# A change to a kernel

A Trainium2 kernel in raw Bass. Each change is traced through the code before it is run; then its result is given, and at the end why.

## The inputs

From the reference program:

~~~python
D_MODEL = 1024
BATCH = 1
SEQ = 256
DEPTH = 2
DEC_BATCH = 1
DEC_SEQ = 2048
PAST_LEN = 128
GRID_W = 64
HEAD_DIM = 64
EPS = 1e-6
NEG = -1e30
NA_HEADS = 8
NA_WIN_H = 8
NA_WIN_W = 16
WB_HEADS = 8
WB_KV_HEADS = 2
WB_WINDOW = 128
WB_BLOCK = 128
T5_BUCKETS = 32
T5_MAX_DIST = 128
MLA_HEADS = 16
MLA_Q_RANK = 256
MLA_KV_RANK = 128
MLA_NOPE = 64
MLA_ROPE = 32
MLA_V = 64
ROPE_THETA = 10000.0
MLA_QBLOCK = 128
NA_W = NA_HEADS * HEAD_DIM
WB_QW = WB_HEADS * HEAD_DIM
WB_KVW = WB_KV_HEADS * HEAD_DIM
EVEN_MIX = NA_W + WB_QW
EVEN_IN = 3 * NA_W + WB_QW + 2 * WB_KVW + EVEN_MIX
ODD_MIX = MLA_HEADS * MLA_V
ODD_IN = MLA_Q_RANK + MLA_KV_RANK + MLA_ROPE + ODD_MIX
N_EVEN = (DEPTH + 1) // 2
N_ODD = DEPTH // 2
kernel_name = "hybrid_natten_swa_mla_encoder"
_drawn_inputs = setup_inputs
def setup_inputs(seed: int = 0) -> dict:
    key = jax.random.key(seed)
    ks = jax.random.split(key, 21)
    D = D_MODEL
    def nrm(k, shape, s):
        return jax.random.normal(k, shape, jnp.float32) * s
    return {
        "x_prompt": nrm(ks[0], (BATCH, SEQ, D), 1.0),
        "x_sample": nrm(ks[1], (DEC_BATCH, DEC_SEQ, D), 1.0),
        "c_prompt": nrm(ks[2], (BATCH, D), 1.0),
        "c_sample": nrm(ks[3], (DEC_BATCH, D), 1.0),
        "ada_w": nrm(ks[4], (DEPTH, D, 3 * D), 0.5 * D ** -0.5),
        "ada_b": nrm(ks[5], (DEPTH, 3 * D), 0.02),
        "norm_g": 1.0 + nrm(ks[6], (DEPTH, D), 0.02),
        "t5_bias": nrm(ks[7], (T5_BUCKETS, WB_HEADS), 0.1),
        "ev_w_in": nrm(ks[8], (N_EVEN, D, EVEN_IN), D ** -0.5),
        "na_rpb": nrm(ks[9], (N_EVEN, NA_HEADS, 2 * NA_WIN_H - 1, 2 * NA_WIN_W - 1), 0.1),
        "wb_sink": nrm(ks[10], (N_EVEN, WB_HEADS), 0.5),
        "ev_w_out": nrm(ks[11], (N_EVEN, EVEN_MIX, D), EVEN_MIX ** -0.5),
        "mla_w_in": nrm(ks[12], (N_ODD, D, ODD_IN), D ** -0.5),
        "mla_q_norm": 1.0 + nrm(ks[13], (N_ODD, MLA_Q_RANK), 0.02),
        "mla_w_qb": nrm(ks[14], (N_ODD, MLA_Q_RANK, MLA_HEADS * (MLA_NOPE + MLA_ROPE)), MLA_Q_RANK ** -0.5),
        "mla_kv_norm": 1.0 + nrm(ks[15], (N_ODD, MLA_KV_RANK), 0.02),
        "mla_w_kvb": nrm(ks[16], (N_ODD, MLA_KV_RANK, MLA_HEADS * (MLA_NOPE + MLA_V)), MLA_KV_RANK ** -0.5),
        "mla_w_out": nrm(ks[17], (N_ODD, ODD_MIX, D), ODD_MIX ** -0.5),
        "final_g": 1.0 + nrm(ks[18], (D,), 0.02),
    }
def setup_inputs(seed=0):
    import zlib
    import numpy as np
    out = dict(_drawn_inputs(seed))
    spreads = {}
    factors = {'ada_b': 6.11,
     'norm_g': 8.0,
     't5_bias': 8.0,
     'na_rpb': 8.0,
     'wb_sink': 8.0,
     'mla_q_norm': 8.0,
     'mla_kv_norm': 8.0,
     'final_g': 2.9}
    for name, (base, spread) in spreads.items():
        noise = np.random.default_rng([zlib.crc32(name.encode()), seed]).standard_normal(out[name].shape)
        drawn = base * np.exp(spread * noise) if base else spread * noise
        out[name] = __import__('jax').numpy.asarray(drawn.astype(out[name].dtype))
    for name, factor in factors.items():
        out[name] = (out[name] * factor).astype(out[name].dtype)
    return out
~~~

## The kernel

This version passes the check below. Parts that the changes do not touch are left out, as marked.

~~~python
from contextlib import ExitStack
import numpy as np
import concourse.bass as bass
from concourse import mybir
FP32 = mybir.dt.float32
FP32R = mybir.dt.float32r
ALU = mybir.AluOpType
ACT = mybir.ActivationFunctionType
AX = mybir.AxisListType
P = 128
D = 1024
KT = D // P
SEQ_S, SEQ_P = 2048, 256
TOK = SEQ_S + SEQ_P
NT = TOK // P
NT_S = SEQ_S // P
CH = 512
CHUNKS = [(c, min(CH, TOK - c)) for c in range(0, TOK, CH)]
NCH = len(CHUNKS)
EPS = 1e-6
NEG = -1e30
HD = 64
# ... lines 23 to 29 left out
RELS = 511
PAIRS = 8
# ... lines 32 to 34 left out
QW = 1024
NKT = NT_S
# ... lines 37 to 85 left out
    for lo, hi in ((0, NT_S), (NT_S, NT)):
# ... lines 87 to 94 left out
def setup_stage(nc, a, m):
    PIECES = 6
    RING = 3
    with ExitStack() as ctx:
        sb = lambda n, s: ctx.enter_context(nc.sbuf_tensor(n, s, FP32))
        sem = lambda n: ctx.enter_context(nc.semaphore(n))
        ps = lambda n, s: ctx.enter_context(nc.psum_tensor(n, s, FP32))
# ... lines 102 to 128 left out
        def _(sp):
            for dst, src in smalls:
                sp.dma_start(dst[:], src).then_inc(small_in, 16)
# ... lines 132 to 140 left out
        def _(act):
# ... lines 142 to 152 left out
            src = t5_rel[:, :].rearrange("h (o r) -> h o r", o=1).broadcast_to([8, P, RELS])
# ... lines 154 to 156 left out
        def _(dve):
# ... lines 158 to 170 left out
            for l in range(2):
# ... lines 172 to 182 left out
                for half in range(2):
                    dve.wait_ge(piece_done, PIECES * l + 5 + half)
# ... lines 185 to 190 left out
        def _(pe):
# ... lines 192 to 194 left out
            for n in range(2 * PIECES):
# ... lines 196 to 202 left out
                else:
                    half = piece - 4
# ... lines 205 to 215 left out
def norm_stage(nc, a, m):
    with ExitStack() as ctx:
        sb = lambda n, s: ctx.enter_context(nc.sbuf_tensor(n, s, FP32))
        sem = lambda n: ctx.enter_context(nc.semaphore(n))
# ... lines 220 to 231 left out
        def _(sp):
# ... lines 233 to 237 left out
        def _(act):
# ... lines 239 to 250 left out
        def _(pe):
# ... lines 252 to 259 left out
        def _(dve):
# ... lines 261 to 279 left out
def local_stage(nc, a, m, window):
# ... lines 281 to 286 left out
    UNITS = [(h, *u) for h in range(2) for u in head_units]
# ... lines 288 to 299 left out
    with ExitStack() as ctx:
        sb = lambda n, s: ctx.enter_context(nc.sbuf_tensor(f"{name}_{n}", s, FP32))
        sem = lambda n: ctx.enter_context(nc.semaphore(f"{name}_{n}"))
        ps = lambda n, s: ctx.enter_context(nc.psum_tensor(f"{name}_{n}", s, FP32))
# ... lines 304 to 331 left out
        out_ps = [ps(f"out{i}", [P, CH]) for i in range(2)]
# ... lines 333 to 336 left out
        scores_done, biased_done, neg_done = sem("scores"), sem("biased"), sem("neg")
        exp_done, sum_done, recip_done, probs_done = sem("exp"), sem("sum"), sem("recip"), sem("probs")
        transposed, probsT_done, pv_done = sem("transp"), sem("probsT"), sem("pv")
# ... lines 340 to 356 left out
        def _(sp):
# ... lines 358 to 364 left out
            with sp.Fori(0, ITER) as it:
                for pp in range(PB):
# ... lines 367 to 376 left out
                    if window:
                        sp.wait_ge(exp_done, pair * U * EX + 1)
# ... lines 379 to 395 left out
        def _(pool):
# ... lines 397 to 412 left out
        def _(pe):
            def project(it, pp):
# ... lines 415 to 418 left out
                for e, (kind, c) in enumerate(chunks[pp]):
# ... lines 420 to 426 left out
                    dst = bank[e % 4]
                    if kind == "v":
                        for i in range(n // P):
                            for k in range(KT):
                                last = nc.tensor.matmul(dst[:, i * VW:(i + 1) * VW], m.hT[:, k, c0 + i * P:c0 + (i + 1) * P],
                                                        w_v[:, k], start=(k == 0), stop=(k == KT - 1))
                    else:
                        for k in range(KT):
                            weights = {"q": w_qg[:, 0, k], "k": w_k[:, k], "g": w_qg[:, 1, k]}[kind]
                            last = nc.tensor.matmul(dst[:, 0:n], weights, m.hT[:, k, c0:c0 + n],
                                                    start=(k == 0), stop=(k == KT - 1))
                    last.then_inc(proj_done, 1)
            def attend(it, pp):
# ... lines 440 to 443 left out
                for i in range(U + 3):
                    if i < U:
                        h, t, k0, nk = UNITS[i][:4]
                        if i >= 2:
                            pe.wait_ge(biased_done, base + (i - 1) + 1)
                        rows = slice(h * HD, (h + 1) * HD)
                        for c in range(0, nk * P, CH):
                            n = min(CH, nk * P - c)
                            last = nc.tensor.matmul(score_ps[i % 2][:, c:c + n], qT[rows, t * P:(t + 1) * P],
                                                    kT[rows, k0 * P + c:k0 * P + c + n], start=True, stop=True)
                        last.then_inc(scores_done, 1)
                    u = i - 2
                    if 0 <= u < U:
# ... lines 457 to 459 left out
                        for j in range(UNITS[u][3]):
# ... lines 461 to 464 left out
                    if 0 <= u < U:
                        h, t, k0, nk = UNITS[u][:4]
# ... lines 467 to 470 left out
                        vc = 0 if window else h * HD
                        for j in range(nk):
                            last = nc.tensor.matmul(out_ps[g % 2][h * HD:(h + 1) * HD, (t % 4) * P:(t % 4 + 1) * P],
                                                    v[:, k0 + j, vc:vc + HD], probsT[:, u % 2, j * P:(j + 1) * P],
                                                    start=(j == 0), stop=(j == nk - 1))
                        last.then_inc(pv_done, 1)
            pe.sem_inc(proj_done, 1)
            with pe.Fori(0, ITER) as it:
# ... lines 479 to 482 left out
        def _(act):
            act.sem_inc(exp_done, 1)
            with act.Fori(0, ITER) as it:
                for pp in range(PB):
                    pair = it * PB + pp
                    base = pair * U
                    for e, (kind, c) in enumerate(chunks[pp]):
# ... lines 490 to 492 left out
                        act.wait_ge(proj_done, it * CPB + (sum(map(len, chunks[:pp])) + e + 1) + 1)
                        if kind == "q":
                            nc.scalar.activation(qT[:, c0:c0 + n], bank[e % 4][:, 0:n], ACT.Copy, scale=HD ** -0.5)\
# ... lines 496 to 500 left out
                    for i in range(U + 2):
                        if i < U:
                            n = UNITS[i][3] * P
                            act.wait_ge(neg_done, base + (i + 1))
                            if window:
                                nc.scalar.activation(esink[:, i:i + 1], sink[:, UNITS[i][0]:UNITS[i][0] + 1], ACT.Exp,
                                                     bias=negpeak[:, i:i + 1]).then_inc(exp_done, 1)
                            if i >= 3:
                                act.wait_ge(transposed, base + (i - 2))
                            nc.scalar.activation(probs[:, i % 3, 0:n], biased[:, i % 2, 0:n], ACT.Exp,
                                                 bias=negpeak[:, i:i + 1], accum_out=total[:, i:i + 1])\
                              .then_inc(exp_done, 1)
                        u = i - 2
                        if 0 <= u < U:
                            n = UNITS[u][3] * P
                            act.wait_ge(transposed, base + (u + 1))
                            if u >= 2:
                                act.wait_ge(pv_done, base + (u - 1))
# ... lines 519 to 521 left out
        def _(dve):
            for primed in (biased_done, mixed_done):
                dve.sem_inc(primed, 1)
            with dve.Fori(0, ITER) as it:
                for pp in range(PB):
                    pair = it * PB + pp
                    base = pair * U
                    for e, (kind, c) in enumerate(chunks[pp]):
# ... lines 530 to 532 left out
                        dve.wait_ge(proj_done, it * CPB + (sum(map(len, chunks[:pp])) + e + 1) + 1)
# ... lines 534 to 541 left out
                    for i in range(U + 4):
                        if i < U:
                            h, n = UNITS[i][0], UNITS[i][3] * P
                            dve.wait_ge(scores_done, base + (i + 1))
                            if i >= 2:
                                dve.wait_ge(exp_done, (base + (i - 1)) * EX + 1)
# ... lines 548 to 560 left out
                        if 0 <= u < U:
                            n = UNITS[u][3] * P
                            dve.wait_ge(exp_done, (base + (u + 1)) * EX + 1)
# ... lines 564 to 573 left out
                        if 0 <= u < U and (u + 1 == U or UNITS[u + 1][1] % 4 == 0):
                            h, t = UNITS[u][:2]
                            g = h * NCH + t // 4
                            c0, n = CHUNKS[t // 4]
                            rows = slice(h * HD, (h + 1) * HD)
                            dve.wait_ge(pv_done, base + (u + 1))
                            nc.vector.tensor_tensor(mixed[rows, c0:c0 + n], out_ps[g % 2][rows, 0:n], gT[rows, c0:c0 + n],
                                                    ALU.mult).then_inc(mixed_done, 1)
def output_stage(nc, a, m, layer):
    final = layer == 1
    name = f"o{layer}"
    with ExitStack() as ctx:
        sb = lambda n, s: ctx.enter_context(nc.sbuf_tensor(f"{name}_{n}", s, FP32))
        sem = lambda n: ctx.enter_context(nc.semaphore(f"{name}_{n}"))
        ps = lambda n, s: ctx.enter_context(nc.psum_tensor(f"{name}_{n}", s, FP32))
        w = sb("w", [P, KT, D])
        mix = sb("mix", [P, 2, KT, CH])
        x = sb("x", [P, 2, 4, D])
        gated = sb("gated", [P, D])
        xn = sb("xn", [P, 2, D])
        junk = gated
# ... lines 595 to 597 left out
        out_ps = [ps(f"out{i}", [P, D]) for i in range(2)]
# ... lines 599 to 601 left out
        out_done, gated_done, x_done = sem("out"), sem("gated"), sem("x")
# ... lines 603 to 608 left out
        def _(sp):
# ... lines 610 to 642 left out
        def _(pe):
# ... lines 644 to 651 left out
            for g, (t0, n) in enumerate(GROUP_TILES):
                pe.wait_ge(mix_in[g % 2], 32 * (g // 2 + 1))
                for i in range(n):
                    t = t0 + i
                    if t >= 2:
                        pe.wait_ge(gated_done, t - 1)
                    for half in range(2):
                        for k in range(KT):
                            last = nc.tensor.matmul(out_ps[t % 2][:, half * CH:(half + 1) * CH],
                                                    mix[:, g % 2, k, i * P:(i + 1) * P], w[:, k, half * CH:(half + 1) * CH],
# ... lines 662 to 668 left out
        def _(act):
# ... lines 670 to 679 left out
        def _(dve):
            def modulate(t):
                dve.wait_ge(xT_done, t + 1)
                b = t // NT_S
# ... lines 684 to 688 left out
            for g, (t0, n) in enumerate(GROUP_TILES):
                dve.wait_ge(mix_in[g % 2], 32 * (g // 2 + 1))
                for i in range(n):
# ... lines 692 to 695 left out
                    nc.vector.tensor_tensor(gated[:], out_ps[t % 2][:], m.gate[layer][:, t // NT_S], ALU.mult)\
                      .then_inc(gated_done, 1)
                    dve.wait_ge(gated_done, t + 1)
                    nc.vector.tensor_tensor(x[:, g % 2, i], x[:, g % 2, i], gated[:], ALU.add).then_inc(x_done, 1)
# ... lines 700 to 716 left out
def latent_stage(nc, a, m):
    with ExitStack() as ctx:
        sb = lambda n, s, d=FP32: ctx.enter_context(nc.sbuf_tensor(f"lt_{n}", s, d))
        sem = lambda n: ctx.enter_context(nc.semaphore(f"lt_{n}"))
        ps = lambda n, s: ctx.enter_context(nc.psum_tensor(f"lt_{n}", s, FP32))
# ... lines 722 to 727 left out
        sq = sb("sq", [P, 3, CH])
        rms = sb("rms", [P, 2, CH])
        rstd = sb("rstd", [P, 2, CH])
        turn = sb("turn", [ROPE, 2, CH])
        kr_f = sb("kr_f", [ROPE, CH])
# ... lines 733 to 735 left out
        lat_ps = [ps(f"lat{i}", [P, CH]) for i in range(3)]
        rope_ps = ps("rope_ps", [2 * ROPE, CH])
        ss_ps = [ps(f"ss{i}", [P, CH]) for i in range(2)]
        gate_ps = [ps(f"gate{i}", [P, CH]) for i in range(2)]
# ... lines 740 to 750 left out
        def _(sp):
# ... lines 752 to 754 left out
            for dst, src in ((w_lat, "mla_w_lat"), (w_rope, "mla_w_rope"), (rope, "rope_k"), (gain, "lat_gain")):
                sp.dma_start(dst[:], a[src]).then_inc(w_in, 16)
# ... lines 757 to 761 left out
            with sp.Fori(0, 4) as r:
# ... lines 763 to 773 left out
        def _(pe):
# ... lines 775 to 799 left out
            with pe.Fori(0, 4) as r:
# ... lines 801 to 813 left out
        def _(act):
# ... lines 815 to 827 left out
            with act.Fori(0, 4) as r:
# ... lines 829 to 837 left out
        def _(dve):
            nc.vector.memset(ones[:], 1.0).then_inc(ones_done, 1)
            dve.wait_ge(w_in, 64)
            for c, (c0, n) in enumerate(CHUNKS):
# ... lines 842 to 852 left out
                nc.vector.tensor_tensor(kr_lo[:, c0:c0 + n], kr_f[:, 0:n], kr_hi[:, c0:c0 + n].bitcast(FP32),
                                        ALU.subtract).then_inc(turn_done, 1)
# ... lines 855 to 864 left out
def mla_stage(nc, a, m):
    ROW = MLA_K
    NU = 1 + 2 * NKT
    LAG = 2
    UNITS = [(0, 0)] + [(1 + x, k) for x in range(2) for k in range(NKT)]
    LAST = [0, NKT, 2 * NKT]
    WIDTH = [SEQ_P, QW, QW]
    TOKEN0 = [SEQ_S, 0, QW]
    NG = len(WIDTH)
    RC = 128
    RECIPS = [w // RC for w in WIDTH]
    RBEFORE = [sum(RECIPS[:g]) for g in range(NG + 1)]
    TASKS = [t for c in range(NCH) for t in (("k", c), ("q", c))] + [("v", c) for c in range(NCH)] + [("pp",)]
    FIRST_PEAK = len(TASKS) - 1
    TASKS += [("s", t, c) for t in range(NT_S) for c in range(SEQ_S // CH)] + [("row",)]
    N_TASKS = len(TASKS)
    PROJ = 3 * NCH
    by_act = [1 if t[0] in "kqv" else 0 for t in TASKS]
    by_dve = [3 if t[0] == "q" else 1 for t in TASKS]
# ... lines 884 to 898 stand in the diff
        sb = lambda n, s, d=FP32: ctx.enter_context(nc.sbuf_tensor(f"ml_{n}", s, d))
        sem = lambda n: ctx.enter_context(nc.semaphore(f"ml_{n}"))
        ps = lambda n, s: ctx.enter_context(nc.psum_tensor(f"ml_{n}", s, FP32))
        w_q = sb("w_q", [P, 2, P])
        w_k, w_v = sb("w_k", [P, HD]), sb("w_v", [P, HD])
        rope = sb("rope", [P, TOK])
        q_hi = [sb(f"q_hi{h}", [ROW + 1, TOK], FP32R) for h in range(2)]
        q_lo = [sb(f"q_lo{h}", [ROW + 1, TOK], FP32R) for h in range(2)]
        k_hi = [sb(f"k_hi{h}", [ROW + 1, TOK], FP32R) for h in range(2)]
        k_lo = [sb(f"k_lo{h}", [ROW + 1, TOK], FP32R) for h in range(2)]
        v_hi = sb("v_hi", [P, NT, 2, P], FP32R)
        v_lo = sb("v_lo", [P, NT, 2, HD], FP32R)
        turn = sb("turn", [MLA_K, 2, 2, CH])
        rotated = sb("rotated", [MLA_K, 2, CH])
        peaks = sb("peaks", [P, 4 * NT_S + 2])
        negpeak = sb("negpeak", [P, NT])
        peak_rows = sb("peak_rows", [NT, P], FP32R)
        p_hi = sb("p_hi", [P, 3, QW], FP32R)
        p_lo = sb("p_lo", [P, 3, QW], FP32R)
        p_f = sb("p_f", [P, 2, QW])
        summed = [sb("summed_p", [P, SEQ_P]), sb("summed", [P, QW])]
        out, gate = sb("out", [HD, QW]), sb("gate", [HD, QW])
        scores = [ps(f"scores{i}", [P, QW]) for i in range(2)]
        out_ps = ps("out_ps", [P, QW])
        aux = [ps(f"aux{i}", [P, CH]) for i in range(2)]
        names = ("w_in rope_in kr_in const prep_mm prep_act prep_dve turned rot rot_hi rot_lo neg rows "
                 "scores exp lo_pool lo_vec pv copied recip out gated gate_in stored started waited")
        S = {n: sem(n) for n in names.split()}
        (w_in, rope_in, kr_in, const_done, prep_mm, prep_act, prep_dve, turned, rot_done, rot_hi, rot_lo, neg_done,
         rows_read, scores_done, exp_done, lo_pool, lo_vec, pv_done, copied, recip_done, out_done, gated_done,
         gate_in, stored, started, waited) = S.values()
# ... lines 930 to 936 stand in the diff
            if n < 0:
                H, n = H - 1, n + NU
            if POOL_LO[n]:
                eng.wait_ge(lo_pool, H * pool_to[-1] + (pool_to[n] + POOL0))
            else:
                eng.wait_ge(lo_vec, H * vec_to[-1] + (vec_to[n] + VEC0))
        @block.sync
        def _(sp):
            sp.sem_inc(started, 1)
            sp.sem_inc(stored, STORED0)
            sp.dma_start(rope[HD:P], a["rope_q"]).then_inc(rope_in, 16)
            for h in range(2):
                sp.dma_start(k_hi[h][HD:MLA_K].bitcast(FP32), m.kr_dram[0]).then_inc(kr_in, 16)
                sp.dma_start(k_lo[h][HD:MLA_K].bitcast(FP32), m.kr_dram[1]).then_inc(kr_in, 16)
            def weights(H):
                sp.wait_ge(started, 1)
                sp.wait_ge(prep_mm, (H - 1) * N_TASKS + (PROJ + MM0))
                for dst, src in ((w_q, "mla_w_q"), (w_k, "mla_w_k"), (w_v, "mla_w_v")):
                    sp.dma_start(dst[:], a[src][H]).then_inc(w_in, 16)
            def rows(H, s):
                sp.wait_ge(rows_read, H + 1)
                sp.dma_start(q_hi[s][ROW:ROW + 1, 0:SEQ_S].bitcast(FP32), peak_rows[0:NT_S].bitcast(FP32))\
                  .then_inc(row_in[s], 16)
                sp.dma_start(q_hi[s][ROW:ROW + 1, SEQ_S:TOK].bitcast(FP32), peak_rows[NT_S:NT].bitcast(FP32))\
                  .then_inc(row_in[s], 16)
            def head(j, s, prepare):
                H = j * 2 + s
                for g in range(NG):
                    w, t0 = WIDTH[g], TOKEN0[g]
# ... lines 966 to 985 stand in the diff
        @block.gpsimd
        def _(pool):
            pool.sem_inc(gated_done, GATED0)
            pool.sem_inc(rot_done, ROT0)
            pool.sem_inc(lo_pool, POOL0)
            last = []
            def turnover():
                for done, value in last:
                    pool.wait_ge(done, value)
            def rotate_sum(H, c):
                turnover()
# ... lines 997 to 999 left out
                nc.gpsimd.tensor_tensor(rotated[HD:MLA_K, c % 2, 0:n], turn[HD:MLA_K, c % 2, 0, 0:n],
                                        turn[HD:MLA_K, c % 2, 1, 0:n], ALU.add).then_inc(rot_done, 1)
                last[:] = [(rot_done, H * NCH + (c + 1 + ROT0))]
            def rotate_lo(H, s, c):
# ... lines 1004 to 1007 left out
                nc.gpsimd.tensor_tensor(q_lo[s][HD:MLA_K, c0:c0 + n], rotated[HD:MLA_K, c % 2, 0:n],
                                        q_hi[s][HD:MLA_K, c0:c0 + n].bitcast(FP32), ALU.subtract).then_inc(rot_lo, 1)
                last[:] = [(rot_lo, H * NCH + (c + 1))]
            def prepare(H, s):
                for kind, *c in TASKS[0:PROJ]:
                    if kind == "q":
                        rotate_sum(H, c[0])
                        rotate_lo(H, s, c[0])
            def gated(H, g):
                w = WIDTH[g]
                turnover()
                pool.wait_ge(gate_in, H * (16 * NG) + 16 * (g + 1))
# ... lines 1020 to 1028 stand in the diff
                        w = CH if n == 0 else QW
                        turnover()
                        pool.wait_ge(exp_done, H * (2 * NU) + (2 * n + 2 + EXP0))
                        pool.wait_ge(pv_done, H * NU + (n - 2 + PV0))
                        nc.gpsimd.tensor_tensor(p_lo[:, n % 3, 0:w], p_f[:, (s * NU + n) % 2, 0:w],
                                                p_hi[:, n % 3, 0:w].bitcast(FP32), ALU.subtract).then_inc(lo_pool, 1)
                        last[:] = [(lo_pool, H * pool_to[-1] + (pool_to[n] + POOL0))]
                    if prepared and step < NU:
                        for i in STEP_TASKS[step]:
                            if TASKS[i][0] == "q":
                                rotate_sum(H + 1, TASKS[i][1])
# ... lines 1040 to 1056 stand in the diff
                return nc.tensor.matmul(dst, lhsT, rhs, start=start, stop=stop)
            def task(H, s, i):
                kind, *at = TASKS[i]
                dst = aux[(s + i) % 2]
                if i >= 2:
                    pe.wait_ge(prep_dve, H * D_ALL + (dve_to[i - 2] + DVE0))
                    if by_act[i - 2]:
                        pe.wait_ge(prep_act, H * A_ALL + act_to[i - 2])
                else:
                    pe.wait_ge(prep_dve, H * D_ALL + (i - 1 + DVE0))
                if i == FIRST_PEAK:
                    pe.wait_ge(prep_act, H * A_ALL + act_to[2 * NCH - 1])
                    pe.wait_ge(rot_hi, H * NCH + (NCH + HI0))
                if kind == "k":
                    c0, n = CHUNKS[at[0]]
                    last = mm(dst[0:HD, 0:n], w_k[:], m.kvlat[:, c0:c0 + n], True, True)
                elif kind == "q":
                    c0, n = CHUNKS[at[0]]
                    for r in range(2):
                        last = mm(dst[:, 0:n], w_q[:, r], m.qlat[:, r, c0:c0 + n], r == 0, r == 1)
                elif kind == "v":
                    c0, n = CHUNKS[at[0]]
                    for t in range(n // P):
                        last = mm(dst[:, t * HD:(t + 1) * HD], m.kvlat[:, c0 + t * P:c0 + (t + 1) * P], w_v[:], True, True)
                elif kind == "pp":
                    for t in range(2):
                        last = mm(dst[:, t * SEQ_P:(t + 1) * SEQ_P], q_hi[s][0:MLA_K, SEQ_S + t * P:SEQ_S + (t + 1) * P],
                                  k_hi[s][0:MLA_K, SEQ_S:TOK], True, True)
                elif kind == "s":
                    t, c = at
                    last = mm(dst[:], q_hi[s][0:MLA_K, t * P:(t + 1) * P], k_hi[s][0:MLA_K, c * CH:(c + 1) * CH],
                              True, True)
                else:
# ... lines 1090 to 1142 stand in the diff
            pe.wait_ge(const_done, 7)
# ... lines 1144 to 1153 stand in the diff
            act.sem_inc(exp_done, EXP0)
            act.sem_inc(rot_hi, HI0)
            act.sem_inc(copied, COPY0)
            def task(H, s, i):
                kind, *at = TASKS[i]
                if not by_act[i]:
                    return
                c0, n = CHUNKS[at[0]]
                src = aux[(s + i) % 2]
                act.wait_ge(prep_mm, H * N_TASKS + (i + 1 + MM0))
                if kind == "v":
                    nc.scalar.activation(v_hi[:, c0 // P:(c0 + n) // P, s, 0:HD],
                                         src[:, 0:n // P * HD].rearrange("p (t d) -> p t d", d=HD), ACT.Copy)\
                      .then_inc(prep_act, 1)
                elif kind == "k":
                    nc.scalar.activation(k_hi[s][0:HD, c0:c0 + n], src[0:HD, 0:n], ACT.Copy).then_inc(prep_act, 1)
                else:
                    nc.scalar.activation(q_hi[s][0:HD, c0:c0 + n], src[0:HD, 0:n], ACT.Copy, scale=MLA_SCALE)\
                      .then_inc(prep_act, 1)
            def rotated_hi(H, s, c):
                c0, n = CHUNKS[c]
                act.wait_ge(rot_done, H * NCH + (c + 1 + ROT0))
                nc.scalar.activation(q_hi[s][HD:MLA_K, c0:c0 + n], rotated[HD:MLA_K, c % 2, 0:n], ACT.Copy)\
                  .then_inc(rot_hi, 1)
            def head(j, s, prepared):
                H = j * 2 + s
                for step in range(NU + LAG):
                    n = step
                    if n < NU:
                        w = CH if n == 0 else QW
                        src = scores[(s * NU + n) % 2]
                        act.wait_ge(scores_done, H * NU + (n + 1))
                        act.wait_ge(pv_done, H * NU + (n - 2 + PV0))
                        wait_lo(act, H, n - 2)
                        nc.scalar.activation(p_f[:, (s * NU + n) % 2, 0:w], src[:, 0:w], ACT.Exp).then_inc(exp_done, 1)
                        nc.scalar.activation(p_hi[:, n % 3, 0:w], src[:, 0:w], ACT.Exp).then_inc(exp_done, 1)
                    if prepared:
                        for i in STEP_TASKS[step]:
                            task(H + 1, 1 - s, i)
                        for i in STEP_TASKS[step - 1] if step else []:
                            if TASKS[i][0] == "q":
                                rotated_hi(H + 1, 1 - s, TASKS[i][1])
                    for g in range(NG):
                        if LAST[g] + LAG == step:
                            act.wait_ge(out_done, H * NG + ((-2, 0, 2)[g] + OUT0))
                            act.wait_ge(pv_done, H * NU + (LAST[g] + 1 + PV0))
                            nc.scalar.activation(osum(g)[:, 0:WIDTH[g]], out_ps[:, 0:WIDTH[g]], ACT.Copy)\
                              .then_inc(copied, 1)
            for i in range(PROJ):
# ... lines 1203 to 1212 stand in the diff
            dve.sem_inc(prep_dve, DVE0)
            dve.sem_inc(out_done, OUT0)
            dve.sem_inc(lo_vec, VEC0)
            for h in range(2):
                nc.vector.memset(k_hi[h][ROW:ROW + 1, :].bitcast(FP32), 1.0).then_inc(const_done, 1)
                nc.vector.memset(k_lo[h][ROW:ROW + 1, :].bitcast(FP32), 0.0).then_inc(const_done, 1)
                nc.vector.memset(q_lo[h][ROW:ROW + 1, :].bitcast(FP32), 0.0).then_inc(const_done, 1)
            nc.vector.memset(v_hi[:, :, :, HD:P].bitcast(FP32), 1.0).then_inc(const_done, 1)
            dve.wait_ge(rope_in, 16)
            def task(H, s, i):
                kind, *at = TASKS[i]
                src = aux[(s + i) % 2]
                dve.wait_ge(prep_mm, H * N_TASKS + (i + 1 + MM0))
                if kind in "kqv":
                    c0, n = CHUNKS[at[0]]
                if kind == "q":
                    dve.wait_ge(rot_done, H * NCH + (max(at[0] - 1, 0) + ROT0))
                    for i2, r in enumerate((HD, MLA_K)):
                        nc.vector.tensor_tensor(turn[HD:MLA_K, at[0] % 2, i2, 0:n], src[r:r + ROPE, 0:n],
                                                rope[r:r + ROPE, c0:c0 + n], ALU.mult).then_inc(turned, 1)
                    dve.wait_ge(turned, H * (2 * NCH) + (2 * at[0] + 2))
# ... lines 1234 to 1236 left out
                if kind == "v":
                    dst = slice(c0 // P, (c0 + n) // P)
                    nc.vector.tensor_tensor(v_lo[:, dst, s, 0:HD], src[:, 0:n // P * HD].rearrange("p (t d) -> p t d", d=HD),
                                            v_hi[:, dst, s, 0:HD].bitcast(FP32), ALU.subtract).then_inc(prep_dve, 1)
                elif kind == "k":
                    nc.vector.tensor_tensor(k_lo[s][0:HD, c0:c0 + n], src[0:HD, 0:n],
                                            k_hi[s][0:HD, c0:c0 + n].bitcast(FP32), ALU.subtract).then_inc(prep_dve, 1)
                elif kind == "q":
                    nc.vector.scalar_tensor_tensor(q_lo[s][0:HD, c0:c0 + n], src[0:HD, 0:n], MLA_SCALE,
                                                   q_hi[s][0:HD, c0:c0 + n].bitcast(FP32), ALU.mult, ALU.subtract)\
                      .then_inc(prep_dve, 1)
                elif kind == "pp":
                    nc.vector.reduce_max(peaks[:, 4 * NT_S:4 * NT_S + 2], src[:].rearrange("p (t k) -> p t k", t=2), AX.X)\
                      .then_inc(prep_dve, 1)
                elif kind == "s":
                    col = 4 * at[0] + at[1]
                    nc.vector.reduce_max(peaks[:, col:col + 1], src[:], AX.X).then_inc(prep_dve, 1)
                    if i == N_TASKS - 2:
                        dve.wait_ge(prep_dve, H * D_ALL + (dve_to[i] + DVE0))
                        nc.vector.tensor_reduce(negpeak[:, 0:NT_S], peaks[:, 0:4 * NT_S].rearrange("p (t c) -> p t c", c=4),
                                                AX.X, ALU.max, negate=True).then_inc(neg_done, 1)
                        nc.vector.tensor_scalar(negpeak[:, NT_S:NT], peaks[:, 4 * NT_S:4 * NT_S + 2], -1.0, None, ALU.mult)\
                          .then_inc(neg_done, 1)
                else:
                    nc.vector.tensor_copy(peak_rows[:], src[0:NT, 0:P]).then_inc(prep_dve, 1)
                    dve.wait_ge(prep_dve, H * D_ALL + (D_ALL + DVE0))
                    dve.sem_inc(rows_read, 1)
            def finish(H, g, i):
                if i < RECIPS[g]:
                    if i == 0:
                        dve.wait_ge(copied, H * NG + (g + 1 + COPY0))
                        dve.wait_ge(stored, H * (16 * NG) + (16 * g + STORED0))
                    nc.vector.reciprocal(out[:, i * RC:(i + 1) * RC], osum(g)[HD:P, i * RC:(i + 1) * RC])\
                      .then_inc(recip_done, 1)
                elif i == RECIPS[g]:
# ... lines 1272 to 1301 stand in the diff
        dram = lambda n, s: nc.dram_tensor(n, s, FP32, kind="Internal").ap()
        sb = lambda n, s: ctx.enter_context(nc.sbuf_tensor(n, s, FP32))
        m.na_skew = dram("na_skew", (8 * NA_R * GRID_W, SKEW))
        m.wb_skew = dram("wb_skew", (8 * P, WB_PITCH))
        m.mixT = dram("mixT", (PAIRS, P, TOK))
        m.gateT = dram("gateT", (PAIRS, P, TOK))
        m.kr_dram = dram("kr_dram", (2, ROPE, TOK))
        x1 = dram("x1", (TOK, D))
        m.x1 = groups(x1[0:SEQ_S], x1[SEQ_S:TOK])
        a["x"] = groups(a["x_sample"], a["x_prompt"])
        a["y"] = [a["y_sample"][t * P:(t + 1) * P] for t in range(NT_S)] + \
                 [a["y_prompt"][t * P:(t + 1) * P] for t in range(NT - NT_S)]
# ... lines 1314 to 1333 left out
def groups(sample, prompt):
    views = [sample[g * CH:(g + 1) * CH].rearrange("(t p) d -> p t d", p=P) for g in range(SEQ_S // CH)]
    return views + [prompt.rearrange("(t p) d -> p t d", p=P)]
def layout(i):
# ... lines 1338 to 1340 left out
    ada = i["ada_w"].reshape(2, KT, P, 6, CH).transpose(0, 3, 2, 1, 4)
# ... lines 1342 to 1350 left out
    out = {
        "x_sample": i["x_sample"][0], "x_prompt": i["x_prompt"][0],
        "c_cols": c.reshape(KT, P, 2).transpose(1, 0, 2),
        "ada_w": ada.reshape(12, P, KT, CH),
# ... lines 1355 to 1378 left out
def kernel(**inputs):
# ... lines 1380 to 1385 left out
    a["y_sample"] = nc.dram_tensor("y_sample", (SEQ_S, D), FP32, kind="ExternalOutput").ap()
    a["y_prompt"] = nc.dram_tensor("y_prompt", (SEQ_P, D), FP32, kind="ExternalOutput").ap()
    build(nc, a)
    r = run_bass_kernel_spmd(nc, [{f"in_{k}": v for k, v in arrays.items()}], core_ids=[0]).results[0]
    return r["y_prompt"].reshape(1, SEQ_P, D), r["y_sample"].reshape(1, SEQ_S, D)
~~~

## The check

Each version is built for the chip and then run in the instruction-level simulator with its race detector on. The run must end, and the outputs must be finite and agree with the reference within bounds. A version can fail by a data race, a semaphore race, a deadlock, NaN or inf, wrong values, a read of memory that it has not written, or a refusal by the build. The simulator fills memory that was never written with NaN and refuses most reads of bytes that still belong to an earlier tile.

## Change 1, to the kernel above

~~~diff
--- before.py
+++ after.py
@@ -884,15 +884,18 @@
     act_to = np.cumsum(by_act).tolist()
     dve_to = np.cumsum(by_dve).tolist()
     A_ALL, D_ALL = act_to[-1], dve_to[-1]
-    STEP_TASKS = [[] for _ in range(NU + LAG)]
+    FIRST, LAST_STEP = 1 + (PROJ + 1) // 2, NU - 4
+    POINT_TASKS = [[[] for _ in range(4)] for _ in range(NU + LAG)]
     for i in range(N_TASKS):
         if i < PROJ:
-            step = 3 + i // 2
+            at = 4 * (1 + i // 2) + 1 + 2 * (i % 2)
+        elif i < N_TASKS - 1:
+            at = 4 * FIRST + (i - PROJ) * 4 * (LAST_STEP + 1 - FIRST) // (N_TASKS - 1 - PROJ)
         else:
-            first = 3 + PROJ // 2 + 1
-            step = first + (i - PROJ) * (NU - 2 - first) // (N_TASKS - PROJ)
-        STEP_TASKS[step].append(i)
-    POOL_LO = [n < 3 or n % 3 == 2 for n in range(NU)]
+            at = 4 * (LAST_STEP + 1) + 3
+        POINT_TASKS[at // 4][at % 4].append(i)
+    STEP_TASKS = [sum(points, []) for points in POINT_TASKS]
+    POOL_LO = [n % 2 == 1 for n in range(NU)]
     pool_to = np.cumsum(POOL_LO).tolist()
     vec_to = np.cumsum([not x for x in POOL_LO]).tolist()
     with ExitStack() as ctx:
@@ -930,7 +933,8 @@
         row_in = [sem(f"row_in{h}") for h in range(2)]
         MM0, DVE0, ROT0, HI0, EXP0, PV0, OUT0, COPY0, GATED0, STORED0 = 1, 2, 1, 1, 4, 3, 3, 1, 1, 16
         POOL0, VEC0 = pool_to[-1], vec_to[-1]
-        FINISH = [LAST[g] + LAG + 2 for g in range(NG - 1)]
+        FINISH = [14, LAST[1] + LAG + 3, 2]
+        ORDER = [(FINISH[g], g) for g in (NG - 1, 0, 1)]
         block = ctx.enter_context(nc.Block())
         osum = lambda g: summed[0 if g == 0 else 1]
         def wait_lo(eng, H, n):
@@ -966,20 +970,22 @@
                     sp.wait_ge(started, 1)
                     sp.wait_ge(gated_done, H * NG + (g + GATED0))
                     sp.dma_start(gate[:, 0:w], m.gateT[j, s * HD:(s + 1) * HD, t0:t0 + w]).then_inc(gate_in, 16)
+                    if g == 1 and prepare:
+                        rows(H + 1, 1 - s)
                     sp.wait_ge(started, 1)
                     sp.wait_ge(gated_done, H * NG + (g + 1 + GATED0))
                     sp.dma_start(m.mixT[j, s * HD:(s + 1) * HD, t0:t0 + w], out[:, 0:w]).then_inc(stored, 16)
                     if g == 0 and prepare == "all":
                         weights(H + 2)
-                    if g == 1 and prepare:
-                        rows(H + 1, 1 - s)
             for dst, src in ((w_q, "mla_w_q"), (w_k, "mla_w_k"), (w_v, "mla_w_v")):
                 sp.dma_start(dst[:], a[src][0]).then_inc(w_in, 16)
             weights(1)
             rows(0, 0)
-            with sp.Fori(0, PAIRS - 1) as j:
-                head(j, 0, "all")
+            head(0, 0, "all")
+            with sp.Fori(0, PAIRS - 2) as j:
                 head(j, 1, "all")
+                head(j + 1, 0, "all")
+            head(PAIRS - 2, 1, "all")
             head(PAIRS - 1, 0, "last")
             head(PAIRS - 1, 1, None)
             sp.wait_ge(stored, 16 * NG * 2 * PAIRS + STORED0)
@@ -1020,9 +1026,9 @@
                 pool.wait_ge(out_done, H * NG + (g + 1 + OUT0))
                 nc.gpsimd.tensor_tensor(out[:, 0:w], out[:, 0:w], gate[:, 0:w], ALU.mult).then_inc(gated_done, 1)
                 last[:] = [(gated_done, H * NG + (g + 1 + GATED0))]
-            def head(j, s, prepared):
+            def head(j, s, prepared, first_head=False):
                 H = j * 2 + s
-                last[:] = [(gated_done, H * NG + GATED0)]
+                last[:] = [(lo_pool, H * pool_to[-1] + POOL0)]
                 for step in range(NU + 1):
                     n = step - 1
                     if n >= 0 and POOL_LO[n]:
@@ -1040,17 +1046,20 @@
                         for i in STEP_TASKS[step - 1] if step else []:
                             if TASKS[i][0] == "q":
                                 rotate_lo(H + 1, 1 - s, TASKS[i][1])
-                    for g in range(NG - 1):
-                        if step == FINISH[g] + RECIPS[g] + 2:
-                            gated(H, g)
-                gated(H, NG - 1)
+                    for first, g in ORDER:
+                        if step == first + RECIPS[g] + 2:
+                            if g < NG - 1:
+                                gated(H, g)
+                            elif not first_head:
+                                gated(H - 1, g)
             prepare(0, 0)
             turnover()
+            head(0, 0, True, first_head=True)
             with pool.Fori(0, PAIRS - 1) as j:
-                head(j, 0, True)
                 head(j, 1, True)
-            head(PAIRS - 1, 0, True)
+                head(j + 1, 0, True)
             head(PAIRS - 1, 1, False)
+            gated(2 * PAIRS - 1, NG - 1)
         @block.tensor
         def _(pe):
             def mm(dst, lhsT, rhs, start, stop):
@@ -1090,53 +1099,55 @@
                     pe.wait_ge(neg_done, H * 2 + 2)
                     last = nc.tensor.transpose(dst[0:NT, 0:P], negpeak[:], m.ident[:])
                 last.then_inc(prep_mm, 1)
-            def score(H, s, n):
-                if n == 0:
+            def score(H, s, n, half):
+                if n == 0 and half == 0:
                     pe.wait_ge(prep_act, H * A_ALL + A_ALL)
                     pe.wait_ge(prep_dve, H * D_ALL + (D_ALL + DVE0))
                     pe.wait_ge(rot_lo, H * NCH + NCH)
                 dst = scores[(s * NU + n) % 2]
-                pe.wait_ge(exp_done, H * (2 * NU) + (2 * (n - 1) + EXP0))
+                if half == 0:
+                    pe.wait_ge(exp_done, H * (2 * NU) + (2 * (n - 1) + EXP0))
                 if n == 0:
-                    parts = [(t * SEQ_P, SEQ_P, NT_S + t, SEQ_S) for t in range(2)]
+                    c, w, kt, q0 = half * SEQ_P, SEQ_P, NT_S + half, SEQ_S
                 else:
-                    g, k = UNITS[n]
-                    parts = [(c, CH, k, TOKEN0[g] + c) for c in range(0, QW, CH)]
-                for c, w, kt, q0 in parts:
-                    keys, qs = slice(kt * P, (kt + 1) * P), slice(q0, q0 + w)
-                    mm(dst[:, c:c + w], k_hi[s][:, keys], q_hi[s][:, qs], True, False)
-                    mm(dst[:, c:c + w], k_hi[s][:, keys], q_lo[s][:, qs], False, False)
-                    last = mm(dst[:, c:c + w], k_lo[s][:, keys], q_hi[s][:, qs], False, True)
-                last.then_inc(scores_done, 1)
-            def weigh(H, s, n):
+                    c, w, kt = half * CH, CH, UNITS[n][1]
+                    q0 = TOKEN0[UNITS[n][0]] + c
+                keys, qs = slice(kt * P, (kt + 1) * P), slice(q0, q0 + w)
+                mm(dst[:, c:c + w], k_hi[s][:, keys], q_hi[s][:, qs], True, False)
+                mm(dst[:, c:c + w], k_hi[s][:, keys], q_lo[s][:, qs], False, False)
+                last = mm(dst[:, c:c + w], k_lo[s][:, keys], q_hi[s][:, qs], False, True)
+                if half == 1:
+                    last.then_inc(scores_done, 1)
+            def weigh(H, s, n, half):
                 g, k = UNITS[n]
-                if n == 0 or k == 0:
-                    pe.wait_ge(copied, H * NG + (g + COPY0))
-                pe.wait_ge(exp_done, H * (2 * NU) + (2 * n + 2 + EXP0))
-                wait_lo(pe, H, n)
+                if half == 0:
+                    if n == 0 or k == 0:
+                        pe.wait_ge(copied, H * NG + (g + COPY0))
+                    pe.wait_ge(exp_done, H * (2 * NU) + (2 * n + 2 + EXP0))
+                    wait_lo(pe, H, n)
                 if n == 0:
-                    parts = [(t * SEQ_P, 0, SEQ_P, NT_S + t, t == 0, t == 1) for t in range(2)]
+                    src, c, w, kt, first, last_k = half * SEQ_P, 0, SEQ_P, NT_S + half, half == 0, half == 1
                 else:
-                    parts = [(c, c, CH, k, k == 0, k == NKT - 1) for c in range(0, QW, CH)]
-                for src, c, w, kt, first, last_k in parts:
-                    hi, lo = p_hi[:, n % 3, src:src + w], p_lo[:, n % 3, src:src + w]
-                    mm(out_ps[:, c:c + w], v_hi[:, kt, s], hi, first, False)
-                    mm(out_ps[0:HD, c:c + w], v_lo[:, kt, s], hi, False, False)
-                    last = mm(out_ps[:, c:c + w], v_hi[:, kt, s], lo, False, last_k)
-                last.then_inc(pv_done, 1)
+                    src, c, w, kt, first, last_k = half * CH, half * CH, CH, k, k == 0, k == NKT - 1
+                hi, lo = p_hi[:, n % 3, src:src + w], p_lo[:, n % 3, src:src + w]
+                mm(out_ps[:, c:c + w], v_hi[:, kt, s], hi, first, False)
+                mm(out_ps[0:HD, c:c + w], v_lo[:, kt, s], hi, False, False)
+                last = mm(out_ps[:, c:c + w], v_hi[:, kt, s], lo, False, last_k)
+                if half == 1:
+                    last.then_inc(pv_done, 1)
             def head(j, s, prepared):
                 H = j * 2 + s
                 pe.wait_ge(row_in[s], j * 32 + 32)
                 for step in range(NU + LAG):
-                    if step < NU:
-                        score(H, s, step)
-                    if prepared:
-                        for i in STEP_TASKS[step]:
+                    for point in range(4):
+                        if point < 2 and step < NU:
+                            score(H, s, step, point)
+                        if point >= 2 and step >= LAG:
+                            weigh(H, s, step - LAG, point - 2)
+                        for i in POINT_TASKS[step][point] if prepared else []:
                             if i == 0:
                                 pe.wait_ge(w_in, H * 48 + 96)
                             task(H + 1, 1 - s, i)
-                    if step >= LAG:
-                        weigh(H, s, step - LAG)
             pe.sem_inc(prep_mm, MM0)
             pe.sem_inc(pv_done, PV0)
             pe.wait_ge(kr_in, 64)
@@ -1144,10 +1155,10 @@
             pe.wait_ge(w_in, 48)
             for i in range(N_TASKS):
                 task(0, 0, i)
+            head(0, 0, True)
             with pe.Fori(0, PAIRS - 1) as j:
-                head(j, 0, True)
                 head(j, 1, True)
-            head(PAIRS - 1, 0, True)
+                head(j + 1, 0, True)
             head(PAIRS - 1, 1, False)
         @block.scalar
         def _(act):
@@ -1203,10 +1214,10 @@
                 task(0, 0, i)
                 if TASKS[i][0] == "q":
                     rotated_hi(0, 0, TASKS[i][1])
+            head(0, 0, True)
             with act.Fori(0, PAIRS - 1) as j:
-                head(j, 0, True)
                 head(j, 1, True)
-            head(PAIRS - 1, 0, True)
+                head(j + 1, 0, True)
             head(PAIRS - 1, 1, False)
         @block.vector
         def _(dve):
@@ -1272,30 +1283,34 @@
                     dve.wait_ge(recip_done, H * RBEFORE[-1] + RBEFORE[g + 1])
                     nc.vector.tensor_tensor(out[:, 0:WIDTH[g]], osum(g)[0:HD, 0:WIDTH[g]], out[:, 0:WIDTH[g]], ALU.mult)\
                       .then_inc(out_done, 1)
-            def head(j, s, prepared):
+            def head(j, s, prepared, first_head=False):
                 H = j * 2 + s
                 for step in range(NU + 1):
                     n = step - 1
                     if n >= 0 and not POOL_LO[n]:
                         dve.wait_ge(exp_done, H * (2 * NU) + (2 * n + 2 + EXP0))
                         dve.wait_ge(pv_done, H * NU + (n - 2 + PV0))
-                        nc.vector.tensor_tensor(p_lo[:, n % 3], p_f[:, (s * NU + n) % 2], p_hi[:, n % 3].bitcast(FP32),
-                                                ALU.subtract).then_inc(lo_vec, 1)
+                        w = CH if n == 0 else QW
+                        nc.vector.tensor_tensor(p_lo[:, n % 3, 0:w], p_f[:, (s * NU + n) % 2, 0:w],
+                                                p_hi[:, n % 3, 0:w].bitcast(FP32), ALU.subtract).then_inc(lo_vec, 1)
                     if prepared:
                         for i in STEP_TASKS[step]:
                             task(H + 1, 1 - s, i)
-                    for g in range(NG - 1):
-                        if 0 <= step - FINISH[g] <= RECIPS[g]:
-                            finish(H, g, step - FINISH[g])
-                for i in range(RECIPS[NG - 1] + 1):
-                    finish(H, NG - 1, i)
+                    for first, g in ORDER:
+                        if 0 <= step - first <= RECIPS[g]:
+                            if g < NG - 1:
+                                finish(H, g, step - first)
+                            elif not first_head:
+                                finish(H - 1, g, step - first)
             for i in range(N_TASKS):
                 task(0, 0, i)
+            head(0, 0, True, first_head=True)
             with dve.Fori(0, PAIRS - 1) as j:
-                head(j, 0, True)
                 head(j, 1, True)
-            head(PAIRS - 1, 0, True)
+                head(j + 1, 0, True)
             head(PAIRS - 1, 1, False)
+            for i in range(RECIPS[NG - 1] + 1):
+                finish(2 * PAIRS - 1, NG - 1, i)
 def build(nc, a):
     m = Mem()
     with ExitStack() as ctx:
~~~

### Trace

1. The diff, hunk by hunk.
- Task table: `POINT_TASKS` holds four points per step, `STEP_TASKS` is derived from it, and `POOL_LO` becomes odd n.
- `FINISH = [14, 21, 2]` and `ORDER = (2,g2), (14,g0), (21,g1)`.
- SP: `rows` moves ahead of the g=1 store, and the loop is re-cut.
- Pool: the initial `last` changes, and `gated` of g=2 moves into the next head.
- PE: `score` and `weigh` are split into halves with tasks between them.
- ACT: the loop is re-cut.
- DVE: p_lo gets width `w`, and `finish` of g=2 moves into the next head.

2. Constants. NKT=16, NU=33, NCH=5, PROJ=15 and N_TASKS=10+5+1+64+1=81. FIRST=9 and LAST_STEP=29. Task 0 sits at step 1 point 1, task 1 at step 1 point 3, task 14 at step 8 point 1. Task 15 is at 36 (step 9 point 0). Task 79 is at 36+64*84//65=118 (step 29 point 2), and task 80 at 123 (step 30 point 3). Positions rise monotonically, so PE, ACT and DVE keep one task order.

3. Can a PE task placed before `score` half 1 wait for ACT, which waits for that score? ACT runs `exp` of step t before its tasks. Tasks that ACT serves are i<15, all at points 1 or 3, and point 1 comes after half 1. Task i waits for `prep_act` of i-2, which lies one step earlier. Task 15 at point 0 needs k/q activations (to step 5), `rot_hi` (ACT step 6) and task 13 (step 7). Task 16 at 37 needs task 14 from step 8. No cycle arises there.

4. Score-peak tasks at point 0 need only `prep_dve` of i-2, perhaps in the same step. DVE step t first does lo of n=t-1, needing exp t-1 and pv through t-4, both earlier in PE order. Row task 80 waits for `neg_done`, raised in DVE step 29. It closes.

5. Is PSUM intact under the split halves? `scores` is [P,1024], and for n≥1 each half has its own bank. For n=0 both halves lie in columns 0:512 of one bank. The group of half 0 ends with its third matmul before half 1 starts, and the PSUM page of the Trainium skill says `first_mm` clears bits and not data. In `weigh`, n=0 starts only in half 0 and accumulates in half 1. Tasks between them write `aux`, another tensor. The `exp_done` and `copied` waits at half 0 precede half 1 on the same queue, and `scores_done` and `pv_done` rise only after half 1.

6. lo counts: odd n gives 16 on Pool, even n gives 17 on DVE, so POOL0=16 and VEC0=17. `wait_lo` at H=0, n=-2 becomes n=31: -16+(16+16)=16, primed. For n=-1 it becomes n=32: -17+(17+17)=17, primed. A middle case, H=1, n=-2, wants lo_pool 32, reached at n=31 of head 0.

7. p_f, p_hi and p_lo slots. Unit 0 now goes to DVE with w=512, exactly what exp wrote and what `weigh` reads. p_lo[n%3] waits for `n - 2 + PV0`, so weigh n-3 is complete; at n=0 of head H the value covers unit 30 of H-1, the same slot since 33%3=0. The slot now changes engine, but the previous writer is ordered through PE's `wait_lo` and `pv_done`. p_f[n%2] is covered by ACT's `wait_lo(n-2)`.

8. Pool's `last`. In a head, gated g=1 runs at step 21+8+2=31, and step 32 does lo of n=31. The last Pool instruction is therefore lo, with count (H-1)*16+16+16 = H*16+16, exactly the new `last`. For head 0 `turnover()` runs before it and 16 is primed. The final `gated(15, 2)` inherits the static value of head 15.

9. Finish order. DVE does g2 of H-1 at steps 2..10, g0 at 14..16 and g1 at 21..29; Pool gates at 12, 18 and 31. `recip_done` is cumulative over 2, 8, 8 and keeps the order g0, g1, g2. `out` reuse: step 14 waits for stored 48H+16, the store of g2 after Pool step 12, which waits for DVE step 10. Step 21 waits for g0, gated at 18 after DVE 16. Step 2 of the next head waits for g1, gated at 31 after DVE 29. No backward edge exists.

10. Can ACT overwrite `summed` while the delayed g2 finish reads it? ACT copies g1 at step 18 behind `out_done` H*3+3, which is g2 of H-1 finished at DVE step 10. The g2 copy at step 34 needs H*3+5, finished at DVE 29. The g0 copy at step 2 needs H*3+1, finished in the previous head. PE's weigh 0 at step 2 needs the g2 copy from ACT step 34 of H-1. Closed.

11. SP with `rows(H+1)` before the g1 store. It waits for `rows_read` H+2, raised at DVE step 30; the gate for g1 is already issued, so Pool step 31 can proceed. The g1 store is first needed at DVE step 2 of H+1. SP then sits on g2 until Pool step 12 of H+1; what is needed before that, `row_in` of H+1 and `w_in` of H+2, was issued in head H. `peak_rows` is rewritten only after PE passed `row_in`, then transposed, then raised `prep_mm`.

12. Do tasks starting at step 1 instead of 3 overwrite operands of head H-1? ACT, DVE and Pool write k_hi, q_hi, v_hi and their lo parts after `prep_mm` of a matmul queued behind all of H-1's weighs. The TensorE page says matmuls complete in program order. One q task falls on each of steps 1..5, so `turn` and `rotated` still take one chunk per step. The waits inside `rotate_sum` and at 1234-1236 are left out, but the relative order of q steps is as before.

13. Loops. SP covers 0, then 1..12 (six trips), then 13, 14, 15. The others cover 0, 1..14 (seven trips), 15. The first g2 finish from a loop is `finish(0, 2, ...)` in head 1, the last is for head 15 after the loop. Weight indices reach 15 at most. `gate_in`, `stored` and `row_in` each have one waited batch in flight, since every next DMA hangs on a consumer of the previous. Final `stored` is 16*3*16+16, matching the wait.

14. Weighing. No fault is found. The riskiest new access is the delayed read of `summed` for g2 during the next head; `act.wait_ge(out_done, H * NG + ((-2, 0, 2)[g] + OUT0))` closes it. The residual risk is the left-out rotate waits. The forecast is a pass.

Verdict before the run: it passes the check (chance of passing: 88 in 100).

### Result

The version passed the check.

## Why change 1 passed

A near version read memory that it had not written, or went out of bounds:

~~~text
RuntimeError: Attempt to read data for sbuf tensor ml_p_f (id: 120) accessed memory that's potentially conflicting with
  - lt_gates (line 719, 
~~~

From that version to this one:

~~~diff
--- before.py
+++ after.py
@@ -1291,6 +1291,7 @@
                         dve.wait_ge(exp_done, H * (2 * NU) + (2 * n + 2 + EXP0))
                         dve.wait_ge(pv_done, H * NU + (n - 2 + PV0))
-                        nc.vector.tensor_tensor(p_lo[:, n % 3], p_f[:, (s * NU + n) % 2], p_hi[:, n % 3].bitcast(FP32),
-                                                ALU.subtract).then_inc(lo_vec, 1)
+                        w = CH if n == 0 else QW
+                        nc.vector.tensor_tensor(p_lo[:, n % 3, 0:w], p_f[:, (s * NU + n) % 2, 0:w],
+                                                p_hi[:, n % 3, 0:w].bitcast(FP32), ALU.subtract).then_inc(lo_vec, 1)
                     if prepared:
                         for i in STEP_TASKS[step]:
~~~

The easiest place to break is unit 0 of a head. Before the change, `POOL_LO = [n < 3 or n % 3 == 2 ...]` sent it to Pool, where `w = CH if n == 0 else QW` protected it. `POOL_LO = [n % 2 == 1 ...]` now gives n=0 to DVE.

ACT's exp for n=0 writes only columns 0:512 of the `p_f` and `p_hi` slots. The near version's DVE line read the full slots, 1024 columns. Its message names a read of `ml_p_f` against `lt_gates`, an earlier stage's tensor. Likely this is the first head's slot 0, where columns 512:1024 had no write yet. The message prints no unit, but the near version differs only in these lines. The new `w` on all three operands limits the access to what exp wrote. The rule, from the stated check, is that most reads of bytes still belonging to an earlier tile are refused.

`weigh` for n=0 reads only columns 0:512 of `p_hi` and `p_lo`, so by the code the surplus columns fed no product. Harm on a chip from the near version is unlikely (not run).

The delayed g=2 finish also holds: ACT's g=1 copy waits for `out_done` 3H+3, which includes that finish of head H-1.

The trace in hindsight. Step 7 decided it: "Unit 0 now goes to DVE with w=512, exactly what exp wrote".

Step 4 is false in "perhaps in the same step". Score-peak tasks are 84/65 points apart, so task i-2 is at least two points back. For a task at point 0 that is always an earlier step.

Step 7 is false in "p_f[n%2]". The slot is `(s * NU + n) % 2`, so with s=1 unit 0 uses slot 1. The reuse distance of two units is unchanged.

Step 14 ranked the read of `summed` as the riskiest access; the near run exposed the width of unit 0.

Step 12 left the waits inside `rotate_sum` and part of DVE's q task open, since those lines are left out. The pass settles them for the simulator only.

To carry over. When a change of a selector such as `POOL_LO` moves a unit to another engine, compare that engine's operand width with what the producer wrote for the shortest unit, especially on the slot's first use.
